# Two-layer transformer block with sparse, differential, cross and latent attention

A Trainium2 kernel in Tile, and a series of changes to it. Each change is traced through the code, then its result is given.

The kernel keeps its activations in fixed SBUF tiles (`R`, `F`, `Q`, `S`) as pairs of high and low float32r parts, and `Ring` objects hand out the scratch tiles and the eight PSUM banks `PS`. Python generators, most of them made by `pipeline`, interleave the stages of projections, attention units and the top-k search, so the order of the `next` calls is the code order of the instructions. TensorE does the matmuls and transposes into PSUM, ScalarE and VectorE evacuate and normalise, GpSimd does the powers and some elementwise work, and the sync queue moves inputs and spilled results. Tiles are reused for one purpose after another, and Tile orders each read and write of a tile by code order. What has to be right in the code is therefore which write comes in front of which read.

## The inputs

The reference program's inputs, by name, type and shape:

~~~text
x: float32 [1, 512, 1024]
mem: float32 [1, 256, 1024]
positions: int32 [1, 512]
g_mix: float32 [1, 1024]
w_in: float32 [1, 1024, 2500]
g_qa: float32 [1, 64]
g_ka: float32 [1, 64]
g_qb: float32 [1, 64]
g_kb: float32 [1, 64]
lam_q1: float32 [1, 64]
lam_k1: float32 [1, 64]
lam_q2: float32 [1, 64]
lam_k2: float32 [1, 64]
w_out: float32 [1, 1024, 1024]
g_xattn: float32 [1, 1024]
g_mem: float32 [1, 1024]
w_xq: float32 [1, 1024, 1024]
w_xk: float32 [1, 1024, 1024]
w_xv: float32 [1, 1024, 1024]
w_xo: float32 [1, 1024, 1024]
g_xq: float32 [1, 256]
g_xk: float32 [1, 256]
g_ffn: float32 [1, 1024]
w_ffn_in: float32 [1, 1024, 5632]
conv_w: float32 [1, 3, 2816]
conv_b: float32 [1, 2816]
w_ffn_out: float32 [1, 2816, 1024]
norm_g_2: float32 [1, 1024]
w_in_2: float32 [1, 1024, 7872]
b_gate_2: float32 [1, 2048]
lb_logits_2: float32 [2, 1024]
hg_norm_g_2: float32 [1, 128]
q_a_g_2: float32 [1, 384]
w_uq_2: float32 [1, 384, 1536]
kv_a_g_2: float32 [1, 256]
w_ukv_2: float32 [1, 256, 2048]
w_proj_a_2: float32 [1, 1024, 1024]
w_proj_b_2: float32 [1, 1024, 1024]
w_out_2: float32 [1, 1024, 1024]
final_norm_g_2: float32 [1024]
~~~

## The kernel

This version passes the check below. Parts that the changes do not touch are left out, as marked.

~~~python
import math
from contextlib import ExitStack
import numpy as np
import concourse.bass as bass
import concourse.tile as tile
import concourse.bacc as bacc
from concourse import mybir
from concourse.bass_utils import run_bass_kernel_spmd
F32 = mybir.dt.float32
F32R = mybir.dt.float32r
I32 = mybir.dt.int32
AF = mybir.ActivationFunctionType
OP = mybir.AluOpType
AX = mybir.AxisListType
P = 128
T = 512
NT = 4
D = 1024
KD = 8
M = 256
DFF = 2816
NF = 22
EPS = 1e-6
NEG = -1.0e30
LOWEST = -3.0e38
HIGHEST = 3.0e38
TAKEN = -3.4e38
_VEC = [("g_mix", 8), ("g_xattn", 8), ("g_mem", 8), ("g_ffn", 8), ("norm_g_2", 8), ("conv_w", 66),
        ("conv_b", 22), ("b_gate_2", 16), ("lb_logits_2", 16), ("hg_norm_g_2", 1), ("g_xq", 2),
        ("g_xk", 2), ("q_a_g_2", 3), ("kv_a_g_2", 2), ("invf", 32)]
_VOFF = {}
# ... lines 32 to 35 left out
NVEC = _o
_BC = ["g_qa", "g_ka", "g_qb", "g_kb", "lam_q1", "lam_k1", "lam_q2", "lam_k2"]
def _consts():
    c = np.zeros((P, 1152), np.float32)
    i = np.arange(P)
    c[:, 0:128] = np.eye(P, dtype=np.float32)
    c[:, 512:640] = np.where(i[None, :] > i[:, None], np.float32(NEG), np.float32(0))
    invf = np.float32(1.0) / (10000.0 ** (np.arange(0, 64, 2) / 64.0)).astype(np.float32)
    inv2 = (10000.0 ** (-np.arange(0, 64, 2) / 64.0)).astype(np.float32)
    ang = np.arange(T, dtype=np.float32)[:, None] * inv2[None, :]
    cs = np.cos(ang.astype(np.float64)).astype(np.float32).reshape(NT, P, 32).transpose(1, 0, 2)
    sn = np.sin(ang.astype(np.float64)).astype(np.float32).reshape(NT, P, 32).transpose(1, 0, 2)
    c[:, 640:896] = np.concatenate([cs, cs], -1).reshape(P, 256)
    c[:, 896:1152] = np.concatenate([-sn, sn], -1).reshape(P, 256)
    m = np.zeros((P, 256), np.int32)
    m[:, 0:128] = i[None, :] > i[:, None]
    m[:, 128:256] = (i[None, :] // 32 == i[:, None] // 32) & (i[None, :] >= i[:, None])
    return c, m, np.broadcast_to(invf[None], (P, 32))
def _body(nc, tc, ctx, d):
    TT = nc.vector.tensor_tensor
    TS = nc.vector.tensor_scalar
    STT = nc.vector.scalar_tensor_tensor
    ACT = nc.scalar.activation
    PTT = nc.gpsimd.tensor_tensor
    PTS = nc.gpsimd.tensor_scalar
    cp = ctx.enter_context(tc.tile_pool(name="cp", bufs=1))
    banks_ctx = ctx.enter_context(ExitStack())
    pp = banks_ctx.enter_context(tc.tile_pool(name="pp", bufs=1, space=bass.MemoryType.PSUM))
    R = [cp.tile([P, 2048], F32, name=f"R{i}") for i in range(12)]
    F = [cp.tile([P, 2048], F32, name=f"F{i}") for i in range(1)]
    Q = [cp.tile([P, 512], F32, name=f"Q{i}") for i in range(8)]
    S = [cp.tile([P, 512], F32, name=f"S{i}") for i in range(16)]
    WR = [cp.tile([P, 1024], F32, name=f"WR{i}") for i in range(3)]
    WH = [cp.tile([P, 1024], F32, name=f"WH{i}") for i in range(4)]
    WL = [cp.tile([P, 1024], F32, name=f"WL{i}") for i in range(4)]
    SMALL = cp.tile([P, 512], F32, name="SMALL")
    PS = [pp.tile([P, 512], F32, name=f"PS{i}") for i in range(8)]
    class Ring:
        def __init__(self, tiles):
            self.t, self.i = tiles, 0
# ... lines 76 to 80 left out
    def sm(n):
        return smalls()[:, :n]
    wr_, wh_, wl_ = Ring(WR), Ring(WH), Ring(WL)
    plin, psc, ptr, pout = Ring(PS[0:3]), Ring(PS[3:5]), Ring(PS[5:7]), Ring(PS[7:8])
    def banks(lin, sc_, tr_, out_):
# ... lines 86 to 89 left out
        assert o <= 8
    def rr(ap):
        return ap.bitcast(F32R)
    def quarters(b):
        return [b[:, i * 512:i * 512 + 512] for i in range(4)]
    def r3(ap, b):
        return ap.rearrange("p (a b) -> p a b", b=b)
    def f32(ap):
        return ap.bitcast(F32)
    cst = cp.tile([P, 640], F32, name="cst")
    identr = cp.tile([P, P], F32, name="identr")
    msk = cp.tile([P, 256], I32, name="msk")
    vec = cp.tile([P, NVEC], F32, name="vec")
    bcv = S[15]
    ones = cp.tile([P, P], F32, name="ones")
    nhalf = cp.tile([P, 64], F32, name="nhalf")
    ident = cst[:, 0:128]
    def cmask(b):
        return cst[:, 512 - 128 * b:640]
    def v_(name, k):
        return vec[:, _VOFF[name] + k:_VOFF[name] + k + 1]
    def vs_(name):
        w = dict(_VEC)[name]
        return vec[:, _VOFF[name]:_VOFF[name] + w]
    def rpow(out, x):
        n = x.shape[-1]
        PTT(out, x, nhalf[:, :n], op=OP.pow)
    def hilo(oh, ol, src, scale=None, pool=False):
        if pool:
            PTS(oh, src, scale, 0.0, op0=OP.mult, op1=OP.add)
            STT(ol, src, scale, f32(oh), op0=OP.mult, op1=OP.subtract)
        elif scale is None:
            ACT(oh, src, AF.Copy)
            TT(ol, src, f32(oh), op=OP.subtract)
        else:
            ACT(oh, src, AF.Copy, scale=scale)
            STT(ol, src, scale, f32(oh), op0=OP.mult, op1=OP.subtract)
    wturn = [0]
    wmode = ["ad", "pd"]
    def setw(*m):
        wmode[:], wturn[0] = m, 0
    def split(src, h, l, raw=None):
# ... lines 132 to 145 left out
        def __init__(self, src, nk, ncol):
            self.per = 1024 // ncol
            self.hi, self.lo = [], []
            for k0 in range(0, nk, self.per):
                n = (min(nk, k0 + self.per) - k0) * ncol
                h, l = wh_(F32R)[:, :n], wl_(F32R)[:, :n]
                split(src[:, k0 * ncol:k0 * ncol + n], h, l)
                self.hi.append(r3(h, ncol))
                self.lo.append(r3(l, ncol))
        def h(self, k, c0, n):
            return self.hi[k // self.per][:, k % self.per, c0:c0 + n]
        def l(self, k, c0, n):
            return self.lo[k // self.per][:, k % self.per, c0:c0 + n]
    def drain(g):
        for _ in g:
            pass
    def pipeline(units, order):
        n = max(len(u) for u in units)
        for i in range(len(units) + n - 1):
            for st_ in order:
                if isinstance(st_, int) and 0 <= i - st_ < len(units) and st_ < len(units[i - st_]):
                    units[i - st_][st_]()
                yield st_
# ... lines 169 to 184 left out
        def __init__(self, nk, hi, lo, n=T):
            self.nk, self.n = nk, n
            self.per = 2048 // n
            self.h = [rr(t) for t in hi]
            self.l = [rr(t) for t in lo]
        def hk(self, k):
            return self.h[k // self.per][:, (k % self.per) * self.n:(k % self.per + 1) * self.n]
        def lk(self, k):
            return self.l[k // self.per][:, (k % self.per) * self.n:(k % self.per + 1) * self.n]
# ... lines 194 to 197 left out
    def lin_tok(X, w, ps, nt, ncol, c0=0):
        s = slice(nt * P, nt * P + P)
        for k in range(X.nk):
            mm3(ps, X.hk(k)[:, s], X.lk(k)[:, s], w.h(k, c0, ncol), w.l(k, c0, ncol),
                k == 0, k == X.nk - 1)
# ... lines 203 to 216 left out
    class Stats:
        def __init__(self, accs, ring, out, pool=True):
            self.accs, self.ring, self.out, self.n, self.pool = accs, ring, out, 0, pool
        def add(self, ap):
            i = self.n % 2
            self.n += 1
            if self.n <= 2:
                ACT(self.accs[i], ap, AF.Square)
                return
            sq = self.ring()
            ACT(sq, ap, AF.Square)
            (PTT if i == 0 and self.pool else TT)(self.accs[i], self.accs[i], sq, op=OP.add)
        def finish(self, wide=True):
            ps = ptr()
            TT(self.accs[0], self.accs[0], self.accs[1], op=OP.add)
            for n in range(NT):
                nc.tensor.matmul(ps[:, n:n + 1], self.accs[0][:, n * P:(n + 1) * P], ones[:, 0:1],
                                 start=True, stop=True)
            m, r = kp(NT), kp(NT)
            TS(m, ps[:, 0:NT], 1.0 / D, EPS, op0=OP.mult, op1=OP.add)
            rpow(r, m)
            if wide:
                bcast_rows(r, self.out, self.ring())
            return m, r
    keep = cp.tile([P, 512], F32, name="keep")
    kq = [0]
    def kp(n):
        kq[0] += n
        return keep[:, kq[0] - n:kq[0]]
    pos = cp.tile([P, NT], I32, name="pos")
# ... lines 247 to 250 left out
    X = Act(KD, R[0:2], R[2:4])
# ... lines 252 to 282 left out
    TWO_PI = 2 * math.pi
# ... lines 284 to 286 left out
    MAGIC = 12582912.0
    LIM = 3.1415925
# ... lines 289 to 331 left out
    def rope_bank(ps, H, nt0, tab, mul=None, nn=2):
        C, S_ = tab
# ... lines 334 to 353 left out
    def head_ss(ps, H, nn=2):
# ... lines 355 to 359 left out
        return s_
    def bc_tok(ap, nt0, H):
        return ap[:, nt0:nt0 + 2].unsqueeze(2).to_broadcast([P, 2, H])
    def tr(out, in_):
        nc.tensor.transpose(out, in_, ident)
    def trr(out, in_):
        nc.tensor.transpose(rr(out), in_, rr(identr))
    def dup(ap):
        n = ap.shape[1]
        return ap.unsqueeze(2).to_broadcast([P, n, 2, 64])
    class Chunk:
        def __init__(self, src, ncol, mid, fin=None, X=X):
            self.src, self.ncol, self.mid, self.fin, self.X = src, ncol, mid, fin, X
        def lin(self, j):
# ... lines 374 to 378 left out
            return ps
        def units(self):
            us = []
            for j in range(2):
                v = {}
                def lin(j=j, v=v):
                    v["ps"] = self.lin(j)
                def mid(j=j, v=v):
                    v["o"] = self.mid(v["ps"], j * 2)
                def fin(j=j, v=v):
                    self.fin(v["o"], j * 2)
                us.append([lin, mid] + ([fin] if self.fin else []))
            return us
    st0 = {}
    def first_units():
        pss = [psc(), psc(), plin(), plin()]
        ys = [t[:, 0:N0] for t in [S[14], S[6]] + quarters(F[0])[2:4]]
        def lin():
            for k in range(KD):
                for n in range(NT):
                    s_ = slice(n * P, n * P + P)
                    mm3(pss[n][:, 0:N0], X.hk(k)[:, s_], X.lk(k)[:, s_], *w0[k], k == 0, k == KD - 1)
            for n in range(NT):
                ACT(ys[n], pss[n][:, 0:N0], AF.Copy)
        us = []
        for n in range(NT):
            v = {}
            def mid(n=n, v=v):
                v["k"] = keys_mid(ys[n], n)
                v["q"] = stack_mid(ys[n][:, 196:N0], n, st0["tab_i"], 1)
            def fin(n=n, v=v):
                keys_fin(v["k"], n)
                pt = ptr()
                for h in range(4):
                    trr(pt[:, h * P:(h + 1) * P], v["q"][0][:, h])
                ACT(qi[:, :, n * P:(n + 1) * P], r3(pt, P), AF.Copy)
            us.append([lin if n == 0 else lambda: None, mid, fin])
        return us
# ... lines 417 to 455 left out
    def stack_fin(hl, nt0, dst):
        for hp in range(2):
            pt = ptr()
            for hh in range(2):
                for nn in range(2):
                    trr(pt[:, (hh * 2 + nn) * P:(hh * 2 + nn + 1) * P], hl[nn][:, hp * 2 + hh])
            ACT(dst[:, hp * 2:hp * 2 + 2, nt0 * P:nt0 * P + 256],
                pt.rearrange("p (h c) -> p h c", h=2), AF.Copy)
# ... lines 464 to 485 left out
        def __init__(self, b):
            self.b = [rr(t).rearrange("p (s k c) -> p s k c", s=2, k=2) for t in b]
        def hk(self, k):
            return self.b[k // 2][:, 0, k % 2]
        def lk(self, k):
            return self.b[k // 2][:, 1, k % 2]
# ... lines 492 to 504 left out
    class Diff:
        def __init__(self, hf, blk):
            self.hf = hf
            self.kb = rr(blk[0]).rearrange("p (s c) -> p s c", s=4)
            self.qb = rr(blk[1]).rearrange("p (s c) -> p s c", s=4)
            self.vb = rr(blk[2]).rearrange("p (j h s c) -> p j h s c", j=4, h=2, s=2)
            self.qs = kp(16)
        def chunks(self):
            def k_mid(ps, nt0):
                rs, t = sm(8), sm(8)
                head_scale(ps, nt0, rs)
                TS(t, rs, 8.0, None, op0=OP.mult)
                return rope_bank(ps, 4, nt0, st0["tab_kb"], t)
            def q_mid(ps, nt0):
                head_scale(ps, nt0, self.qs[:, nt0 * 4:nt0 * 4 + 8].rearrange("p (n h) -> p n h", n=2), True)
                return rope_bank(ps, 4, nt0, st0["tab_qb"])
            def v_mid(ps, nt0):
                for nn in range(2):
                    n = nt0 + nn
                    src = ps[:, nn * 256:nn * 256 + 256].rearrange("p (h c) -> p h c", h=2)
                    hilo(self.vb[:, n, :, 0], self.vb[:, n, :, 1], src, st0["r"][:, n:n + 1])
            c = self.hf * 3
            return [Chunk(d["w_inc"][c], 256, k_mid, lambda o, nt0: pair_fin(o, nt0, self.kb)),
                    Chunk(d["w_inc"][c + 1], 256, q_mid, lambda o, nt0: pair_fin(o, nt0, self.qb)),
                    Chunk(d["w_inc"][c + 2], 256, v_mid)]
        def units(self, order, fring, rring, out):
            us = []
            for b in order:
                us += self.pair(b, fring, rring, out)
            return us
        def pair(self, b, fring, rring, out):
            hf, kb, qb, vb, qs = self.hf, self.kb, self.qb, self.vb, self.qs
            N = P * (b + 1)
# ... lines 538 to 577 left out
            def stage_d():
# ... lines 579 to 584 left out
                for hh in range(2):
                    ACT(on[:, 256 + hh * P:256 + (hh + 1) * P], on[:, hh * P:(hh + 1) * P], AF.Square,
                        accum_out=ssq[:, hh:hh + 1])
                ACT(q1, v["s1"][:, :, 0], AF.Square, scale=math.sqrt(EPS) / om)
                for hh in range(2):
                    TS(t[:, hh:hh + 1], ssq[:, hh:hh + 1], 1.0 / (128 * om * om), q1[:, hh:hh + 1],
                       op0=OP.mult, op1=OP.add)
                rpow(rs, t)
                for hh in range(2):
                    ACT(on[:, hh * P:(hh + 1) * P], on[:, hh * P:(hh + 1) * P], AF.Copy, scale=rs[:, hh:hh + 1])
                v["on"] = on
            def stage_e():
                on = v["on"]
                pt = ptr()
                for hh in range(2):
                    tr(pt[:, hh * P:(hh + 1) * P], on[:, hh * P:(hh + 1) * P])
                o = Ob.b[hf][:, :, :, b * P:(b + 1) * P]
                hilo(o[:, 0], o[:, 1], r3(pt[:, 0:256], P))
            def st(f, *a):
                return lambda: f(*a)
            return [[st(stage_a, 0), st(stage_b, 0), st(stage_c, 0)],
                    [st(stage_a, 1), st(stage_b, 1), st(stage_c, 1), stage_d, stage_e]]
    qa = [rr(t).rearrange("p (h c) -> p h c", h=4) for t in (R[8], R[9])]
    qas = kp(32).rearrange("p (n h) -> p n h", n=NT)
    def qa_chunk(g):
        def mid(ps, nt0):
            head_scale(ps, nt0, qas[:, nt0:nt0 + 2, g * 4:g * 4 + 4], True)
            return stack_mid(ps, nt0, st0["tab_qa"])
        return Chunk(d["w_inc"][6 + g], 256, mid, lambda hl, nt0: stack_fin(hl, nt0, qa[g]))
    df0, df1 = Diff(0, R[8:11]), Diff(1, [R[7], R[11], R[6]])
    stream = first_units()
    for c in df0.chunks() + df1.chunks() + [qa_chunk(0), qa_chunk(1)]:
        stream += c.units()
    LIN, MID, FIN = 0, 1, 2
    setw("ad")
    proj = pipeline(stream, (LIN, FIN, MID, None, "end"))
    next(proj)
    m0, r0 = st.finish(wide=False)
    m64 = kp(NT)
    TS(m64, m0, 64 * EPS, None, op0=OP.mult)
    mep = kp(NT)
    TS(mep, m0, EPS, None, op0=OP.mult)
    rsq = kp(NT)
    TT(rsq, r0, r0, op=OP.mult)
    st0.update(r=r0, rsq=rsq, m64=m64, mep=mep)
# ... lines 630 to 637 left out
    st0["tab_qa"] = rope_table([0], 1, tabs[4][:, :256], tabs[4][:, 256:])
    lam = kp(2)
    lt = sA()
    for j in range(2):
# ... lines 642 to 647 left out
    LINIT = 0.8 - 0.6 * math.exp(-0.3 * 0)
# ... lines 649 to 657 left out
    def index():
        for b in range(1, 4):
            N = P * (b + 1)
            for h in range(4):
                ps = psc()[:, :N]
                for j in range(2):
                    nc.tensor.matmul(ps, qi[:, h, b * P:(b + 1) * P], rr(ki[j])[:, :N], start=j == 0, stop=j == 1)
                rl = sB_idx()[:, :N]
                ACT(rl, ps, AF.Relu)
# ... lines 667 to 671 left out
            nc.vector.copy_predicated(sc[b][:, b * P:N], msk[:, 0:128], low)
    best = kp(16)
    best = Ring([best[:, 0:8], best[:, 8:16]])
    def topk():
        for b in range(1, 4):
# ... lines 677 to 682 left out
                yield
            TS(sc[b], sc[b], TAKEN, NEG, op0=OP.is_gt, op1=OP.mult)
            chosen.append(b)
    chosen = [0]
    for i, _ in enumerate(index()):
        next(proj)
        if i == 11:
            steps(proj, "end")
    tk, paced = topk(), False
    turn = [0]
    def tick():
        turn[0] += 1
        if turn[0] % 8 == 0 or turn[0] > 60:
            next(tk, None)
    for _ in range(5):
        next(proj)
        next(tk)
    for _ in range(16):
        next(tk)
    paced = True
    banks(3, 2, 2, 1)
    plin.t, psc.t = PS[1:4], [PS[0], PS[4]]
    sAr.t, sAr.i = Q[0:2], 0
    for _ in pipeline(df0.units((3, 2, 1, 0), Ring(S[12:16] + quarters(F[0])[2:4]), Ring(Q[4:8]), pout),
                      (0, 3, 2, 1, 4)):
        next(proj, None)
        tick()
    drain(proj)
    setw("ad")
    Oa = Act(4, R[0:1], R[1:2])
    banks(2, 2, 2, 2)
    poA, poB = Ring(pout.t[0:1]), Ring(pout.t[1:2])
    fD, rD = Ring(S[0:4] + quarters(F[0])), Ring(Q[4:8])
    def dsa_unit(g, b):
        N = P * (b + 1)
        mask = cmask(0) if b == 0 else sc[b]
        v = {}
        def stage_a():
# ... lines 721 to 723 left out
            for q2 in range(2):
                pss = []
                for hh in range(2):
                    ps = psc()[:, :N]
                    for j in range(2):
                        nc.tensor.matmul(ps, qa[g][:, q2 * 2 + hh, b * P:(b + 1) * P], rr(ka[j])[:, :N],
                                         start=j == 0, stop=j == 1)
                    pss.append(ps)
                dst = [v["s"][q2 * 2 + hh][:, :N] for hh in range(2)]
                s2 = su[:, q2 * 2:q2 * 2 + 2]
# ... lines 734 to 737 left out
        def stage_b():
            po = poB()[:, 0:256]
            def pv(j, ph, pl):
                for par in range(2):
                    mm3(po, va[:, j, par], va[:, j, 2 + par], ph[:, par * 256:par * 256 + 256],
                        pl[:, par * 256:par * 256 + 256], j == 0 and par == 0, j == b and par == 1)
            last = None
            for j in range(b + 1):
                pt = ptr()
                for par in range(2):
                    for pr in range(2):
                        i = par * 2 + pr
                        tr(pt[:, i * P:(i + 1) * P], v["s"][pr * 2 + par][:, j * P:(j + 1) * P])
                ph, pl = rD(F32R), rD(F32R)
                hilo(ph, pl, pt)
                if last:
                    pv(*last)
                last = j, ph, pl
            pv(*last)
            dh = r3(Oa.h[0], T)[:, g * 2:g * 2 + 2, b * P:(b + 1) * P]
            dl = r3(Oa.l[0], T)[:, g * 2:g * 2 + 2, b * P:(b + 1) * P]
            hilo(dh, dl, r3(po, P))
        return [stage_a, stage_b]
    MX = Act(KD, R[2:3], R[3:4], n=M)
    mts = []
    for c in range(2):
        mt_ = wr_()
        mts.append(mt_)
        nc.sync.dma_start(mt_, d["memT"][:, c * 1024:(c + 1) * 1024])
        for k in range(4 * c, 4 * c + 4):
            hilo(MX.hk(k), MX.lk(k), mt_[:, (k % 4) * M:(k % 4 + 1) * M], v_("g_mem", k))
        ACT(mt_, mt_, AF.Square)
    mm_, rm, mme, ggx = kp(2), kp(2), kp(2), kp(2)
    TT(ggx, vs_("g_xq"), vs_("g_xk"), op=OP.mult)
    mring = Ring(S[8:11])
    def mem_stats():
        pt = ptr()
        for mt in range(2):
            for k in range(KD):
                c_ = slice((k % 4) * M + mt * P, (k % 4) * M + mt * P + P)
                nc.tensor.matmul(pt[:, mt:mt + 1], mts[k // 4][:, c_], ones[:, 0:1], start=k == 0, stop=k == KD - 1)
        TS(mm_, pt[:, 0:2], 1.0 / D, EPS, op0=OP.mult, op1=OP.add)
        rpow(rm, mm_)
        TS(mme, mm_, EPS, None, op0=OP.mult)
    mem_stats()
    def mem_units(h):
        v = {}
        def lin(name):
            w = W(d[name][h], KD, 256)
            v[name] = ps = plin()
            for mt in range(2):
                lin_tok(MX, w, ps[:, mt * 256:mt * 256 + 256], mt, 256)
        def k_mid():
            ps = v["w_xk"]
            s_ = sm(2)
            kn = v["kn"] = mring()
            for mt in range(2):
                ACT(kn[:, mt * 256:mt * 256 + 256], ps[:, mt * 256:mt * 256 + 256], AF.Square,
                    accum_out=s_[:, mt:mt + 1])
            t = sm(2)
            STT(t, s_, 1.0 / 256, mme, op0=OP.mult, op1=OP.add)
            rk = sm(2)
            rpow(rk, t)
            for mt in range(2):
                ACT(kn[:, mt * 256:mt * 256 + 256], ps[:, mt * 256:mt * 256 + 256], AF.Copy, scale=rk[:, mt:mt + 1])
        def k_fin():
            kn = v["kn"]
            pt = ptr()
            for dt in range(2):
                for mt in range(2):
                    tr(pt[:, (dt * 2 + mt) * P:(dt * 2 + mt + 1) * P],
                       kn[:, mt * 256 + dt * P:mt * 256 + dt * P + P])
            kf = mring()
            for dt in range(2):
                ACT(kf[:, dt * 256:dt * 256 + 256], pt[:, dt * 256:dt * 256 + 256], AF.Copy, scale=ggx[:, dt:dt + 1])
            nc.sync.dma_start(d["kv"][h][:, 0:512], kf)
        def v_mid():
            ps = v["w_xv"]
            vf = mring()
            for mt in range(2):
                ACT(vf[:, mt * 256:mt * 256 + 256], ps[:, mt * 256:mt * 256 + 256], AF.Copy, scale=rm[:, mt:mt + 1])
            nc.sync.dma_start(d["kv"][h][:, 512:1024], vf)
        return [[lambda: lin("w_xk"), k_mid, k_fin], [lambda: lin("w_xv"), v_mid]]
    dsa = pipeline([[]] * 2 + [dsa_unit(g, b) for b in range(4) for g in range(2)], (0, None, 1, None, None))
    mem = pipeline([u for h in range(4) for u in mem_units(h)], (LIN, None, FIN, MID, None))
    for _ in pipeline(df1.units((3, 2, 1, 0), Ring(S[11:16]), Ring(Q[0:2]), poA), (0, 3, 2, 1, 4)):
        next(dsa, None)
        next(mem, None)
        tick()
    drain(dsa)
    drain(mem)
    setw("ap")
    class Join:
        nk = 8
        def __init__(self, a, b):
            self.a, self.b = a, b
        def hk(self, k):
            return self.a.hk(k) if k < 4 else self.b.hk(k - 4)
        def lk(self, k):
            return self.a.lk(k) if k < 4 else self.b.lk(k - 4)
    O = Join(Oa, Ob)
    banks(3, 2, 2, 1)
    hT = quarters(F[0]) + S[0:4]
    for k in range(KD):
        nc.sync.dma_start(hT[k], d["xT"][:, k * T:(k + 1) * T])
    st = Stats(S[4:6], Ring([S[6], S[15]]), None)
    def residual_lin(Xo, wname, st, gname, Xn, ks=None):
        for c in range(4):
            w = W(d[wname][c], KD, 256)
            for jj in range(2):
                j = c * 2 + jj
                ps = plin()
                lin_feat(Xo, w, jj * P, ps, ks)
                TT(hT[j], ps, hT[j], op=OP.add)
                hilo(Xn.hk(j), Xn.lk(j), hT[j], v_(gname, j))
                st.add(hT[j])
        return Xn
    X1 = residual_lin(O, "w_out", st, "g_xattn", Act(KD, R[8:10], [R[11], R[7]]), [4, 5, 0, 1, 6, 7, 2, 3])
    m1, r1 = st.finish(wide=False)
    qx = Act(KD, R[0:2], R[2:4])
    qsx = kp(16)
    m256 = kp(NT)
    TS(m256, m1, 256 * EPS, None, op0=OP.mult)
    sC = Ring(S[7:11])
    def xq(h):
        w = W(d["w_xq"][h], KD, 256)
        sq = [sC(), sC()]
        for dt in range(2):
            ps = plin()
            lin_feat(X1, w, dt * P, ps)
            hilo(qx.hk(h * 2 + dt), qx.lk(h * 2 + dt), ps)
            ACT(sq[dt], ps, AF.Square)
        PTT(sq[0], sq[0], sq[1], op=OP.add)
        return sq[0]
    def xq_stats(h, sq):
        pt = ptr()
        for n in range(NT):
            nc.tensor.matmul(pt[:, n:n + 1], sq[:, n * P:(n + 1) * P], ones[:, 0:1], start=True, stop=True)
        t = sm(NT)
        TT(t, pt[:, 0:NT], m256, op=OP.add)
        rpow(qsx[:, h * 4:h * 4 + 4], t)
    O2 = Act(KD, [R[4], R[10]], R[5:7])
    pr_ = Ring(S[11:15])
    ptr_s, kvr = Ring(Q[4:8]), Ring(S[4:7] + S[15:16])
    def load_kv(h, j):
        src = kvr()
        nc.sync.dma_start(src, d["kv"][h][:, j * 512:j * 512 + 512])
        hl = [rr(t) for t in Q[2 * j:2 * j + 2]]
        hilo(hl[0], hl[1], src)
        return hl
    def xattn(h):
        v = {"P": []}
        def stage_q():
            v["sq"] = xq(h)
            v["k"] = load_kv(h, 0)
        def scores(np_):
            kvs = v["k"]
            ps = psc()
            for nn in range(2):
                n = np_ * 2 + nn
                for dt in range(2):
                    s_ = slice(n * P, n * P + P)
                    mm3(ps[:, nn * 256:nn * 256 + 256], qx.hk(h * 2 + dt)[:, s_], qx.lk(h * 2 + dt)[:, s_],
                        kvs[0][:, dt * 256:dt * 256 + 256], kvs[1][:, dt * 256:dt * 256 + 256],
                        dt == 0, dt == 1)
            mx, nb, su, ri = sm(2), sm(2), sm(2), sm(2)
            nc.vector.tensor_reduce(mx, r3(ps, 256), axis=AX.X, op=OP.max)
            scl = qsx[:, h * 4 + np_ * 2:h * 4 + np_ * 2 + 2]
            STT(nb, mx, -1.0, scl, op0=OP.mult, op1=OP.mult)
            pt_ = pr_()
            v["P"].append(pt_)
            for nn in range(2):
                ACT(pt_[:, nn * 256:nn * 256 + 256], ps[:, nn * 256:nn * 256 + 256], AF.Exp,
                    scale=scl[:, nn:nn + 1], bias=nb[:, nn:nn + 1], accum_out=su[:, nn:nn + 1])
            nc.vector.reciprocal(ri, su)
            for nn in range(2):
                PTS(pt_[:, nn * 256:nn * 256 + 256], pt_[:, nn * 256:nn * 256 + 256], ri[:, nn:nn + 1], 0.0,
                    op0=OP.mult, op1=OP.add)
        def stage_a():
            xq_stats(h, v["sq"])
            for np_ in range(2):
                scores(np_)
        def stage_b():
            v["v"] = load_kv(h, 1)
            v["p"] = []
            for mt in range(2):
                pt = ptr()
                for n in range(NT):
                    o = (n % 2) * 256 + mt * P
                    tr(pt[:, n * P:(n + 1) * P], v["P"][n // 2][:, o:o + P])
                ph, pl = ptr_s(F32R), ptr_s(F32R)
                hilo(ph, pl, pt)
                v["p"].append((ph, pl))
        def stage_c():
            kvs, phl = v["v"], v["p"]
            for dt in range(2):
                ps = plin()
                for mt in range(2):
                    s_ = slice(mt * 256 + dt * P, mt * 256 + dt * P + P)
                    mm3(ps, kvs[0][:, s_], kvs[1][:, s_], phl[mt][0], phl[mt][1], mt == 0, mt == 1)
                hilo(O2.hk(h * 2 + dt), O2.lk(h * 2 + dt), ps)
        return [stage_q, stage_a, stage_b, stage_c]
    drain(pipeline([xattn(h) for h in range(4)], (1, 0, 3, 2)))
    rb2 = S[15]
    st = Stats(S[4:6], Ring([S[6], S[14]]), rb2)
    X2 = residual_lin(O2, "w_xo", st, "g_ffn", Act(KD, R[8:10], [R[11], R[7]]))
    st.finish()
    setw("ad", "pd")
    sG = Ring(S[7:13])
    GELU_C = math.sqrt(2.0 / math.pi)
    rb3 = S[14]
    st = Stats(S[4:6], Ring([S[6], S[13]]), rb3)
    X3 = Act(KD, R[8:10], R[10:12])
    for half in range(2):
        G = Act(11, R[0:3], R[3:6])
        for i in range(11):
            f = half * 11 + i
            w = W(d["w_fi"][f], KD, 256)
            pa = plin()
            lin_feat(X2, w, 0, pa)
            a = sG()
# ... lines 959 to 963 left out
            u = sG()
            ACT(u, c, AF.Square)
            PTS(u, u, 0.044715, 1.0, op0=OP.mult, op1=OP.add)
            PTT(u, u, c, op=OP.mult)
            th = sG()
            ACT(th, u, AF.Tanh, scale=GELU_C)
            STT(th, th, 1.0, c, op0=OP.add, op1=OP.mult)
            pg = plin()
            lin_feat(X2, w, P, pg)
            g = th
            STT(g, pg, 0.5, th, op0=OP.mult, op1=OP.mult)
            hilo(G.hk(i), G.lk(i), g)
        for j in range(KD):
            w = W(d["w_fo"][half * KD + j], 11, P)
            ps = plin()
            lin_feat(G, w, 0, ps)
            t = sG()
# ... lines 981 to 983 left out
            else:
                TT(hT[j], hT[j], t, op=OP.add)
                hilo(X3.hk(j), X3.lk(j), hT[j], v_("norm_g_2", j))
                st.add(hT[j])
    nc.sync.dma_start(S[15], d["cst"][:, 640:1152])
    tab2 = (S[15][:, 0:256].rearrange("p (n d c) -> p n d c", n=NT, d=1),
            S[15][:, 256:512].rearrange("p (n d c) -> p n d c", n=NT, d=1))
    hb = kp(16)
    TS(hb, vs_("b_gate_2"), 0.5, None, op0=OP.mult)
    hg = kp(1)
    TS(hg, vs_("hg_norm_g_2"), 0.5, None, op0=OP.mult)
    l0 = vec[:, _VOFF["lb_logits_2"]:_VOFF["lb_logits_2"] + 8]
    l1 = vec[:, _VOFF["lb_logits_2"] + 8:_VOFF["lb_logits_2"] + 16]
    mx = sm(8)
    e = sm(16)
    TT(mx, l0, l1, op=OP.max)
    TT(e[:, 0:8], l0, mx, op=OP.subtract)
    TT(e[:, 8:16], l1, mx, op=OP.subtract)
    ACT(e, e, AF.Exp)
    den, lb, fA, fB = sm(8), sm(8), kp(8), kp(8)
    TT(den, e[:, 0:8], e[:, 8:16], op=OP.add)
    nc.vector.reciprocal(den, den)
    TT(lb, e[:, 0:8], den, op=OP.mult)
    TS(fA, lb, 0.5, 0.5, op0=OP.mult, op1=OP.add)
    TS(fB, lb, -0.5, 0.5, op0=OP.mult, op1=OP.add)
    cqS = [r3(S[7 + k], P) for k in range(3)]
    cvS = [S[12 + n // 2][:, (n % 2) * 256:(n % 2) * 256 + 256] for n in range(NT)]
    ssq = sm(8)
    qsc = kp(NT)
    kpe = Q[0:2]
    sX = Ring(S[10:12])
    PTr = Ring(quarters(R[6]))
    def swap_rope(src, t1, t2, nt0, nn, H, tab):
        C, S_ = tab
        def tb(tb_, lo, hi):
            return tb_[:, nt0:nt0 + nn, :, lo:hi].to_broadcast([P, nn, H, hi - lo]) if H > 1 \
                else tb_[:, nt0:nt0 + nn, :, lo:hi]
        TT(t1, src, tb(C, 0, 64), op=OP.mult)
        TT(t2[:, :, :, 0:32], src[:, :, :, 32:64], tb(S_, 0, 32), op=OP.mult)
        TT(t2[:, :, :, 32:64], src[:, :, :, 0:32], tb(S_, 32, 64), op=OP.mult)
    def latent_mid0(ps, nt0):
        jk = sX()
        for nn in range(2):
            ACT(jk[:, nn * 256:nn * 256 + 256], ps[:, nn * 256:nn * 256 + 256], AF.Square,
                accum_out=ssq[:, nt0 + nn:nt0 + nn + 1])
        for k in range(2):
            nc.vector.tensor_copy(cqS[k][:, nt0:nt0 + 2], r3(ps, 256)[:, :, k * P:(k + 1) * P])
    def latent_mid1(ps, nt0):
        jk = sX()
        for nn in range(2):
            ACT(jk[:, nn * 128:nn * 128 + 128], ps[:, nn * 256:nn * 256 + 128], AF.Square,
                accum_out=ssq[:, 4 + nt0 + nn:5 + nt0 + nn])
        nc.vector.tensor_copy(cqS[2][:, nt0:nt0 + 2], r3(ps, 256)[:, :, 0:128])
        t = sX()
# ... lines 1038 to 1047 left out
        kl = kk[:, 256:512].rearrange("p (n d c) -> p n d c", n=2, d=2)
        ACT(kh, dup(o), AF.Copy)
        TT(kl, dup(o), f32(kh), op=OP.subtract)
        return kk
    def latent_fin1(kk, nt0):
        pt = ptr()
        for j in range(2):
            for nn in range(2):
                trr(pt[:, (j * 2 + nn) * P:(j * 2 + nn + 1) * P], kk[:, j * 256 + nn * P:j * 256 + nn * P + P])
        for j in range(2):
            ACT(rr(kpe[j])[:, nt0 * P:nt0 * P + 256], pt[:, j * 256:j * 256 + 256], AF.Copy)
        if nt0 == 0:
            return
        t = sm(NT)
        TT(t, ssq[:, 0:4], ssq[:, 4:8], op=OP.add)
        m192 = sm(NT)
        TS(m192, m3, 192 * EPS, None, op0=OP.mult)
        STT(t, t, 0.5, m192, op0=OP.mult, op1=OP.add)
        rpow(t, t)
        ACT(qsc, t, AF.Copy, scale=-1.0)
        for k in range(3):
            pt = ptr()
            for n in range(NT):
                tr(pt[:, n * P:(n + 1) * P], cqS[k][:, n])
            hilo(cqT.hk(k), cqT.lk(k), pt, v_("q_a_g_2", k))
    def latent_mid2(ps, nt0):
        jk = sX()
        s_, t = sm(2), sm(2)
        for nn in range(2):
            ACT(jk[:, nn * 256:nn * 256 + 256], ps[:, nn * 256:nn * 256 + 256], AF.Square,
                accum_out=s_[:, nn:nn + 1])
        STT(t, s_, 1.0 / 256, me[:, nt0:nt0 + 2], op0=OP.mult, op1=OP.add)
        rk = sm(2)
        rpow(rk, t)
        for nn in range(2):
            ACT(cvS[nt0 + nn], ps[:, nn * 256:nn * 256 + 256], AF.Copy, scale=rk[:, nn:nn + 1])
    def latent_fin2(_, nt0):
        if nt0 == 0:
            return
        for k in range(2):
            pt = ptr()
            for n in range(NT):
                tr(pt[:, n * P:(n + 1) * P], cvS[n][:, k * P:(k + 1) * P])
            hilo(cvT.hk(k), cvT.lk(k), pt, v_("kv_a_g_2", k))
    cqT = Act(3, R[0:1], R[1:2])
    cvT = Act(2, [R[2][:, 0:1024]], [R[2][:, 1024:2048]])
    latent = pipeline([u for c in (Chunk(d["w_m2"], 256, latent_mid2, latent_fin2, X3),
                                   Chunk(d["w_m0"], 256, latent_mid0, None, X3),
                                   Chunk(d["w_m1"], 192, latent_mid1, latent_fin1, X3)) for u in c.units()],
                      (LIN, FIN, MID, "end"))
    next(latent)
    m3, rt3 = st.finish()
    me = kp(NT)
    TS(me, m3, EPS, None, op0=OP.mult)
    for _ in range(4):
        steps(latent, "end")
    sH = Ring([S[4], S[5], S[6]])
    for n in range(NT):
        for c in range(2):
            pt = ptr()
            for k in range(4):
                tr(pt[:, k * P:(k + 1) * P], hT[c * 4 + k][:, n * P:(n + 1) * P])
            o = sH()
            ACT(o, pt, AF.Copy)
            nc.sync.dma_start(d["h3"][n][:, c * 512:(c + 1) * 512], o)
        steps(latent, "end")
    drain(latent)
    setw("ad", "pd")
    tails = [R[0][:, 1536:2048], R[1][:, 1536:2048]]
    qkr = Ring([R[3], R[4], R[5], R[7]])
    PT = rr(R[6]).rearrange("p (j s c) -> p j s c", j=4, s=2)
    qpr, zr, vr = Ring(Q[2:4] + tails), Ring(S[0:4]), Ring(Q[4:8])
    sM, sP = Ring(S[4:8]), Ring(S[8:12])
    def double_silu(X, w, c0, dst, tmp):
        ps = plin()
        lin_feat(X, w, c0, ps)
        y = tmp()
        TT(y, ps, rb3, op=OP.mult)
        t = tmp()
        ACT(t, y, AF.Tanh, scale=0.5)
        STT(dst, t, 1.0, y, op0=OP.add, op1=OP.mult)
    class Mla:
        def __init__(self, g):
            self.g = g
# ... lines 1132 to 1173 left out
        def head(self):
            return [self.q_nope, self.q_rope if self.g % 2 == 0 else lambda: next(gt), self.k_nope, self.q_rope_T]
# ... lines 1176 to 1178 left out
        def unit(self, hh, b):
            g = self.g
            v = {}
            def stage_a():
                qn, kn, qp = self.qn, self.kn, self.qp
                N = P * (b + 1)
# ... lines 1185 to 1194 left out
            def stage_b():
                N = P * (b + 1)
# ... lines 1197 to 1249 left out
    p2 = ctx.enter_context(tc.tile_pool(name="p2", bufs=1, space=bass.MemoryType.PSUM))
    PS = [p2.tile([P, 512], F32, name=f"PT{i}") for i in range(4)]
    plin.t, ptr.t, pout.t = PS[0:2], PS[2:3], PS[3:4]
    pairs = Ring([p2.tile([P, 1024], F32, name=f"PU{i}") for i in range(2)])
# ... lines 1254 to 1269 left out
    NQ = 352
    DTS = kp(32)
    Vs = {}
    class Head:
        def __init__(self, h):
            self.h, self.p, self.hh = h, h // 2, h % 2
        def values(self):
            w = W(d["w_hv"][self.p], KD, 256)
            V = Vr(F32R).rearrange("p (n h s c) -> p n h s c", n=NT, h=2, s=2)
# ... lines 1279 to 1283 left out
        def bc32(self, a):
            return a.unsqueeze(2).to_broadcast([P, 16, 32])
# ... lines 1286 to 1353 left out
        def scores(self):
            X, Y = self.X, self.Y
# ... lines 1356 to 1419 left out
    YB, YA = Act(KD, [R[0], R[2]], [R[4], R[7]]), Act(KD, [R[1], R[3]], [R[5], R[6]])
    MG = Act(KD, R[8:10], R[10:12])
# ... lines 1422 to 1469 left out
    def first_use(j, g, ps):
        STT(m1[j], g, 1.0, ps, op0=OP.add, op1=OP.mult)
# ... lines 1472 to 1494 left out
    for n in range(NT):
# ... lines 1496 to 1499 left out
        for i, (c, o, m) in enumerate(pieces):
# ... lines 1501 to 1507 left out
            STT(xc, ps, 0.5, xc, op0=OP.mult, op1=OP.add)
            ACT(sj()[:, :m], xc, AF.Square, accum_out=so[:, n, i:i + 1])
            if i == 0:
                TS(t, so[:, n, 0:1], 1.0 / D, EPS, op0=OP.mult, op1=OP.add)
            else:
                t0, t = t, sm(1)
                STT(t, so[:, n, i:i + 1], 1.0 / D, t0, op0=OP.mult, op1=OP.add)
            if n == NT - 1 and i == 0:
                TT(xc, xc, fng[0], op=OP.mult)
        r = sm(1)
        rpow(r, t)
        for i, (c, o, m) in enumerate(pieces):
            xc = x[c][:, o:o + m]
            if n == NT - 1 and i == 0:
                ACT(xc, xc, AF.Copy, scale=r)
            else:
                STT(xc, xc, r, fng[c][:, o:o + m], op0=OP.mult, op1=OP.mult)
            nc.sync.dma_start(d["out"][n * P:(n + 1) * P, c * 512 + o:c * 512 + o + m], xc)
def _prep(i):
    f = {k: np.asarray(v) for k, v in i.items()}
    a = {}
    def lay(x):
        n = x.shape[0] // P
        return np.ascontiguousarray(x.reshape(n, P, -1).transpose(1, 0, 2).reshape(P, -1))
    x = f["x"][0]
    a["xT"] = lay(np.ascontiguousarray(x.T))
    a["memT"] = lay(np.ascontiguousarray(f["mem"][0].T))
    a["pos"] = np.ascontiguousarray(f["positions"][0].reshape(NT, P).T)
    a["cst"], a["msk"], invf = _consts()
    cols = []
    for n, w in _VEC:
        cols.append(invf if n == "invf" else f[n].reshape(w, P).T)
    a["vec"] = np.ascontiguousarray(np.concatenate(cols, 1))
    a["bcv"] = np.ascontiguousarray(np.broadcast_to(np.concatenate([f[n].reshape(-1) for n in _BC])[None], (P, 512)))
    a["fng"] = np.ascontiguousarray(np.broadcast_to(f["final_norm_g_2"][None], (P, D)))
    def chunks(w, w_=256):
        return np.ascontiguousarray(np.stack([lay(w[:, c:c + w_]) for c in range(0, w.shape[1], w_)]))
    w = f["w_in"][0]
    q_a, k_a, v_a, q_i, k_i, w_i, q_b, k_b, v_b = np.split(w, np.cumsum([512, 64, 64, 256, 64, 4, 512, 512])[:].tolist(), 1)
    a["w_in0"] = lay(np.concatenate([k_a, k_i, v_a, w_i, q_i], 1))
    a["w_inc"] = np.ascontiguousarray(np.stack(
        [lay(x) for x in (k_b[:, :256], q_b[:, :256], v_b[:, :256], k_b[:, 256:], q_b[:, 256:], v_b[:, 256:],
                          q_a[:, :256], q_a[:, 256:])]))
    for n in ("w_out", "w_xq", "w_xk", "w_xv", "w_xo"):
        a[n] = chunks(f[n][0])
    w = f["w_ffn_in"][0]
    a["w_fi"] = np.ascontiguousarray(np.stack(
        [lay(np.concatenate([w[:, i * P:(i + 1) * P], w[:, DFF + i * P:DFF + (i + 1) * P]], 1))
         for i in range(NF)]))
    w = f["w_ffn_out"][0]
    a["w_fo"] = np.ascontiguousarray(np.stack(
        [lay(w[h * 1408:(h + 1) * 1408, j * P:(j + 1) * P]) for h in range(2) for j in range(KD)]))
    w = f["w_in_2"][0]
    hq, hf, hi, hz, cq, ckv, kr, mz, gl = np.split(w, np.cumsum([1024] * 4 + [384, 256, 64, 1024]).tolist(), 1)
    a["w_m0"] = lay(cq[:, :256])
    a["w_m1"] = lay(np.concatenate([cq[:, 256:], kr], 1))
    a["w_m2"] = lay(ckv)
    a["w_mz"], a["w_gl"] = chunks(mz), chunks(gl, 128)
    a["w_hv"] = chunks(hi)
    a["w_hg"], a["w_hq"], a["w_hz"] = chunks(hf, 128), chunks(hq, 128), chunks(hz, 128)
# ... lines 1568 to 1579 left out
def kernel(**inputs):
    a = _prep(inputs)
    nc = bacc.Bacc("TRN2", target_bir_lowering=False, num_devices=1)
    d = {n: nc.dram_tensor(n + "_d", v.shape, mybir.dt.from_np(v.dtype), kind="ExternalInput").ap()
         for n, v in a.items()}
    d["kv"] = nc.dram_tensor("kv_d", (4, P, 1024), F32, kind="Internal").ap()
    for n, sh in (("h3", (NT, P, D)), ("ya", (4, P, T)), ("yb", (KD, 2, P, T)), ("gate", (16, P, T))):
        d[n] = nc.dram_tensor(n + "_d", sh, F32, kind="Internal").ap()
    d["out"] = nc.dram_tensor("out_d", (T, D), F32, kind="ExternalOutput").ap()
# ... lines 1589 to 1594 left out
~~~

## The check

Each version is built for the chip and then run in the instruction-level simulator with its race detector on. The run must end, and the outputs must be finite and agree with the reference within bounds. A version can fail by a data race (a PSUM bank conflict among them), a semaphore race, a deadlock, NaN or inf, wrong values, a read of memory that it has not written, or a refusal by the build. The simulator fills memory that was never written with NaN and refuses most reads of bytes that still belong to an earlier tile. Tile gives a tile its slot at its first write; tiles of one tag take their slots in the order in which the code first writes them, while other ready work may be reordered; a deadlock over slots is found when the kernel is built.

## Change 1, to the kernel above

~~~diff
--- before.py
+++ after.py
@@ -613,7 +613,8 @@
         return Chunk(d["w_inc"][6 + g], 256, mid, lambda hl, nt0: stack_fin(hl, nt0, qa[g]))
     df0, df1 = Diff(0, R[8:11]), Diff(1, [R[7], R[11], R[6]])
     stream = first_units()
-    for c in df0.chunks() + df1.chunks() + [qa_chunk(0), qa_chunk(1)]:
+    ch1 = df1.chunks()
+    for c in df0.chunks() + ch1[:2] + [qa_chunk(0), qa_chunk(1), ch1[2]]:
         stream += c.units()
     LIN, MID, FIN = 0, 1, 2
     setw("ad")
@@ -692,7 +693,7 @@
     turn = [0]
     def tick():
         turn[0] += 1
-        if turn[0] % 8 == 0 or turn[0] > 60:
+        if turn[0] % 5 == 0 or turn[0] > 60:
             next(tk, None)
     for _ in range(5):
         next(proj)
@@ -759,26 +760,27 @@
             hilo(dh, dl, r3(po, P))
         return [stage_a, stage_b]
     MX = Act(KD, R[2:3], R[3:4], n=M)
-    mts = []
+    mms = kp(2)
     for c in range(2):
         mt_ = wr_()
-        mts.append(mt_)
+        nc.sync.dma_start(mt_, d["memN"][:, c * 1024:(c + 1) * 1024])
+        ACT(mt_, mt_, AF.Square, accum_out=mms[:, c:c + 1])
+    for c in range(2):
+        mt_ = wr_()
         nc.sync.dma_start(mt_, d["memT"][:, c * 1024:(c + 1) * 1024])
         for k in range(4 * c, 4 * c + 4):
             hilo(MX.hk(k), MX.lk(k), mt_[:, (k % 4) * M:(k % 4 + 1) * M], v_("g_mem", k))
-        ACT(mt_, mt_, AF.Square)
     mm_, rm, mme, ggx = kp(2), kp(2), kp(2), kp(2)
     TT(ggx, vs_("g_xq"), vs_("g_xk"), op=OP.mult)
     mring = Ring(S[8:11])
     def mem_stats():
-        pt = ptr()
-        for mt in range(2):
-            for k in range(KD):
-                c_ = slice((k % 4) * M + mt * P, (k % 4) * M + mt * P + P)
-                nc.tensor.matmul(pt[:, mt:mt + 1], mts[k // 4][:, c_], ones[:, 0:1], start=k == 0, stop=k == KD - 1)
-        TS(mm_, pt[:, 0:2], 1.0 / D, EPS, op0=OP.mult, op1=OP.add)
+        TS(mm_, mms, 1.0 / D, EPS, op0=OP.mult, op1=OP.add)
         rpow(rm, mm_)
         TS(mme, mm_, EPS, None, op0=OP.mult)
+    for c in range(2):
+        mt_ = wr_()
+        nc.sync.dma_start(mt_, d["memN"][:, c * 1024:(c + 1) * 1024])
+        ACT(mt_, mt_, AF.Square, accum_out=mms[:, c:c + 1])
     mem_stats()
     def mem_units(h):
         v = {}
@@ -1532,6 +1534,7 @@
     x = f["x"][0]
     a["xT"] = lay(np.ascontiguousarray(x.T))
     a["memT"] = lay(np.ascontiguousarray(f["mem"][0].T))
+    a["memN"] = lay(f["mem"][0])
     a["pos"] = np.ascontiguousarray(f["positions"][0].reshape(NT, P).T)
     a["cst"], a["msk"], invf = _consts()
     cols = []
~~~

The change moves the last `df1` chunk behind the two `qa_chunk` projections, has `tick` advance `topk` at every fifth turn, and takes the memory statistics from `memN` rows squared into `mms`, in two identical loops. Two things are to be checked: whether `stack_fin` writes `R[8]` and `R[9]` only after the last `df0` reads of them, and whether `mms` holds each token's sum of squares exactly once.

`first_units()` gives stream units 0 to 3, `df0` has 4 to 9 and `ch1[:2]` has 10 to 13, so `qa_chunk(0)` starts at unit 14. `proj` yields five times a step with FIN second, so the `fin` of unit u runs in call 5(u+2)+2 of `next(proj)`. The `df0` loop also makes five calls a step. Its unit 0 is block 3, whose queries, tokens 384 to 511, come from the `fin` of stream unit 7, call 47. Its unit 7, block 0, reaches the same stage 35 calls later, after at least 82.

Call 82 is the `fin` of unit 14. `qa[0]` is `R[8]`, and `stack_fin` with `nt0` 0 fills columns 0 to 255 of all four 512-column slots, the slots of `df0.kb`. Tile follows code order, so block 0 reads `qa` data as keys.

`lay` puts token c·128+p in row p of half c. `accum_out` replaces its column, as `k_mid` needs with its unzeroed `sm(2)`, so the second loop stores equal sums and `mms` holds. Rows 0 to 127 attend with wrong keys.

Verdict: it gives wrong values.

Result: the version gave wrong values.

~~~text
output 0 (1, 512, 1024): relative error 6.487e-01 (under 2e-2 is asked for); farthest at (0, 90, 508): -20.716716766357422 for 21.759706497192383
~~~

## Change 2, to the kernel above

~~~diff
--- before.py
+++ after.py
@@ -787,6 +787,8 @@
             v[name] = ps = plin()
             for mt in range(2):
                 lin_tok(MX, w, ps[:, mt * 256:mt * 256 + 256], mt, 256)
+            if h == 0 and name == "w_xk":
+                mem_stats()
         def k_mid():
             ps = v["w_xk"]
             s_ = sm(2)
@@ -826,7 +828,6 @@
         tick()
     drain(dsa)
     drain(mem)
-    setw("ap")
     class Join:
         nk = 8
         def __init__(self, a, b):
@@ -1063,8 +1064,7 @@
         m192 = sm(NT)
         TS(m192, m3, 192 * EPS, None, op0=OP.mult)
         STT(t, t, 0.5, m192, op0=OP.mult, op1=OP.add)
-        rpow(t, t)
-        ACT(qsc, t, AF.Copy, scale=-1.0)
+        rpow(qsc, t)
         for k in range(3):
             pt = ptr()
             for n in range(NT):
@@ -1091,9 +1091,9 @@
             hilo(cvT.hk(k), cvT.lk(k), pt, v_("kv_a_g_2", k))
     cqT = Act(3, R[0:1], R[1:2])
     cvT = Act(2, [R[2][:, 0:1024]], [R[2][:, 1024:2048]])
-    latent = pipeline([u for c in (Chunk(d["w_m2"], 256, latent_mid2, latent_fin2, X3),
-                                   Chunk(d["w_m0"], 256, latent_mid0, None, X3),
-                                   Chunk(d["w_m1"], 192, latent_mid1, latent_fin1, X3)) for u in c.units()],
+    latent = pipeline([u for c in (Chunk(d["w_m0"], 256, latent_mid0, None, X3),
+                                   Chunk(d["w_m1"], 192, latent_mid1, latent_fin1, X3),
+                                   Chunk(d["w_m2"], 256, latent_mid2, latent_fin2, X3)) for u in c.units()],
                       (LIN, FIN, MID, "end"))
     next(latent)
     m3, rt3 = st.finish()
~~~

The change calls `mem_stats` again inside the first `w_xk` `lin`, drops `setw("ap")`, writes `qsc` directly with `rpow`, and runs the `w_m2` chunk last in `latent`. Two things are to be checked: whether the `mts` tiles still hold the squared `memT` when that second call reads them, and whether every reader of `qsc` expects the sign that `rpow` gives.

`mts` keeps two of the three `WR` tiles, taken in succession by `wr_()`. The first `lin` builds `W(d[name][h], KD, 256)` before it calls `mem_stats`. There `per` is 4, so two 1024-column pieces are staged, each a DRAM slice passed to `split` with no `raw` tile. The raw ring hands out its third tile and then `mts[0]`, which now holds weights.

The second `mem_stats` reads `mts[k // 4]`, so k 0 to 3 add raw weights where 512 squared features belong. All those bytes are written, so nothing stops the run. `rm` and `mme` are replaced ahead of the first `k_mid`, and `v_mid` scales every value row by the wrong `rm`.

`ACT(qsc, t, AF.Copy, scale=-1.0)` stored a negative factor. `rpow` is `pow` of a positive sum, so `qsc` becomes positive. The diff alters no reader of `qsc`, so each gets the opposite sign. This is a second fault, met later, because `latent` runs long after `mem`. The outputs are wrong.

Verdict: it gives wrong values.

Result: the version gave wrong values.

~~~text
output 0 (1, 512, 1024): relative error 4.083e-01 (under 2e-2 is asked for); farthest at (0, 357, 961): -4.327960014343262 for 11.312359809875488
~~~

## Change 3, to the kernel above

~~~diff
--- before.py
+++ after.py
@@ -692,7 +692,7 @@
     turn = [0]
     def tick():
         turn[0] += 1
-        if turn[0] % 8 == 0 or turn[0] > 60:
+        if turn[0] % 3 == 0 or turn[0] > 60:
             next(tk, None)
     for _ in range(5):
         next(proj)
@@ -759,26 +759,23 @@
             hilo(dh, dl, r3(po, P))
         return [stage_a, stage_b]
     MX = Act(KD, R[2:3], R[3:4], n=M)
-    mts = []
+    mms = kp(2)
     for c in range(2):
         mt_ = wr_()
-        mts.append(mt_)
         nc.sync.dma_start(mt_, d["memT"][:, c * 1024:(c + 1) * 1024])
         for k in range(4 * c, 4 * c + 4):
             hilo(MX.hk(k), MX.lk(k), mt_[:, (k % 4) * M:(k % 4 + 1) * M], v_("g_mem", k))
-        ACT(mt_, mt_, AF.Square)
     mm_, rm, mme, ggx = kp(2), kp(2), kp(2), kp(2)
     TT(ggx, vs_("g_xq"), vs_("g_xk"), op=OP.mult)
     mring = Ring(S[8:11])
     def mem_stats():
-        pt = ptr()
-        for mt in range(2):
-            for k in range(KD):
-                c_ = slice((k % 4) * M + mt * P, (k % 4) * M + mt * P + P)
-                nc.tensor.matmul(pt[:, mt:mt + 1], mts[k // 4][:, c_], ones[:, 0:1], start=k == 0, stop=k == KD - 1)
-        TS(mm_, pt[:, 0:2], 1.0 / D, EPS, op0=OP.mult, op1=OP.add)
+        TS(mm_, mms, 1.0 / D, EPS, op0=OP.mult, op1=OP.add)
         rpow(rm, mm_)
         TS(mme, mm_, EPS, None, op0=OP.mult)
+    for c in range(2):
+        mt_ = wr_()
+        nc.sync.dma_start(mt_, d["memN"][:, c * 1024:(c + 1) * 1024])
+        ACT(mt_, mt_, AF.Square, accum_out=mms[:, c:c + 1])
     mem_stats()
     def mem_units(h):
         v = {}
@@ -852,7 +849,9 @@
                 hilo(Xn.hk(j), Xn.lk(j), hT[j], v_(gname, j))
                 st.add(hT[j])
         return Xn
+    plin.t = PS[0:5]
     X1 = residual_lin(O, "w_out", st, "g_xattn", Act(KD, R[8:10], [R[11], R[7]]), [4, 5, 0, 1, 6, 7, 2, 3])
+    plin.t, plin.i = PS[0:3], 0
     m1, r1 = st.finish(wide=False)
     qx = Act(KD, R[0:2], R[2:4])
     qsx = kp(16)
@@ -938,6 +937,7 @@
                 hilo(O2.hk(h * 2 + dt), O2.lk(h * 2 + dt), ps)
         return [stage_q, stage_a, stage_b, stage_c]
     drain(pipeline([xattn(h) for h in range(4)], (1, 0, 3, 2)))
+    plin.t = PS[0:5] + PS[7:8]
     rb2 = S[15]
     st = Stats(S[4:6], Ring([S[6], S[14]]), rb2)
     X2 = residual_lin(O2, "w_xo", st, "g_ffn", Act(KD, R[8:10], [R[11], R[7]]))
@@ -1006,6 +1006,7 @@
     TT(lb, e[:, 0:8], den, op=OP.mult)
     TS(fA, lb, 0.5, 0.5, op0=OP.mult, op1=OP.add)
     TS(fB, lb, -0.5, 0.5, op0=OP.mult, op1=OP.add)
+    plin.t, plin.i = PS[0:3], 0
     cqS = [r3(S[7 + k], P) for k in range(3)]
     cvS = [S[12 + n // 2][:, (n % 2) * 256:(n % 2) * 256 + 256] for n in range(NT)]
     ssq = sm(8)
@@ -1532,6 +1533,7 @@
     x = f["x"][0]
     a["xT"] = lay(np.ascontiguousarray(x.T))
     a["memT"] = lay(np.ascontiguousarray(f["mem"][0].T))
+    a["memN"] = lay(f["mem"][0])
     a["pos"] = np.ascontiguousarray(f["positions"][0].reshape(NT, P).T)
     a["cst"], a["msk"], invf = _consts()
     cols = []
~~~

The change takes the memory statistics from `memN` rows squared into `mms`, has `tick` advance `topk` at every third turn, and widens `plin` to more PSUM banks around both `residual_lin` calls and the feed-forward. Two things are to be checked: whether column `mt` of `mms` sums the tokens that `mem_stats` assigns to it, and whether the banks `plin` borrows hold no result still awaited by another ring.

`lay(f["mem"][0])` makes two halves of 1024 columns, and row p of half c is token c·128+p. `ACT(mt_, mt_, AF.Square, accum_out=mms[:, c:c + 1])` sums that token's 1024 squares. `mem_stats` turns column mt into `rm` and `mme`, and `k_mid` and `v_mid` apply column mt to `lin_tok` output of tokens mt·128 onward. The loop stands before the `mem_stats()` call. Its second `wr_()` returns to the first `memT` tile, whose `hilo` reads come earlier in code, so Tile holds the load behind them. The column assignment is right.

After `banks(3, 2, 2, 1)`, `PS[3]` and `PS[4]` belong to `psc` and `PS[7]` to `pout`. The first widening follows `drain(dsa)` and `drain(mem)`. In `residual_lin` each `ps` is consumed by `TT(hT[j], ps, hT[j], op=OP.add)` before the next `plin()`, and `plin` is back on `PS[0:3]` before `scores` calls `psc()`.

The second widening follows the drained `xattn` pipeline. The `ptr` bank of `finish` is `PS[5]` or `PS[6]`, outside the borrowed set, and the reset precedes `latent`. No awaited result is overwritten.

Verdict: it passes the check.

Result: the version passed the check.

## Change 4, on top of change 3

~~~diff
--- before.py
+++ after.py
@@ -613,7 +613,8 @@
         return Chunk(d["w_inc"][6 + g], 256, mid, lambda hl, nt0: stack_fin(hl, nt0, qa[g]))
     df0, df1 = Diff(0, R[8:11]), Diff(1, [R[7], R[11], R[6]])
     stream = first_units()
-    for c in df0.chunks() + df1.chunks() + [qa_chunk(0), qa_chunk(1)]:
+    ch1 = df1.chunks()
+    for c in df0.chunks() + ch1[:2] + [qa_chunk(0), qa_chunk(1), ch1[2]]:
         stream += c.units()
     LIN, MID, FIN = 0, 1, 2
     setw("ad")
@@ -692,7 +693,7 @@
     turn = [0]
     def tick():
         turn[0] += 1
-        if turn[0] % 3 == 0 or turn[0] > 60:
+        if turn[0] % 5 == 0 or turn[0] > 60:
             next(tk, None)
     for _ in range(5):
         next(proj)
@@ -772,10 +773,6 @@
         TS(mm_, mms, 1.0 / D, EPS, op0=OP.mult, op1=OP.add)
         rpow(rm, mm_)
         TS(mme, mm_, EPS, None, op0=OP.mult)
-    for c in range(2):
-        mt_ = wr_()
-        nc.sync.dma_start(mt_, d["memN"][:, c * 1024:(c + 1) * 1024])
-        ACT(mt_, mt_, AF.Square, accum_out=mms[:, c:c + 1])
     mem_stats()
     def mem_units(h):
         v = {}
@@ -849,9 +846,7 @@
                 hilo(Xn.hk(j), Xn.lk(j), hT[j], v_(gname, j))
                 st.add(hT[j])
         return Xn
-    plin.t = PS[0:5]
     X1 = residual_lin(O, "w_out", st, "g_xattn", Act(KD, R[8:10], [R[11], R[7]]), [4, 5, 0, 1, 6, 7, 2, 3])
-    plin.t, plin.i = PS[0:3], 0
     m1, r1 = st.finish(wide=False)
     qx = Act(KD, R[0:2], R[2:4])
     qsx = kp(16)
@@ -937,7 +932,6 @@
                 hilo(O2.hk(h * 2 + dt), O2.lk(h * 2 + dt), ps)
         return [stage_q, stage_a, stage_b, stage_c]
     drain(pipeline([xattn(h) for h in range(4)], (1, 0, 3, 2)))
-    plin.t = PS[0:5] + PS[7:8]
     rb2 = S[15]
     st = Stats(S[4:6], Ring([S[6], S[14]]), rb2)
     X2 = residual_lin(O2, "w_xo", st, "g_ffn", Act(KD, R[8:10], [R[11], R[7]]))
@@ -1006,7 +1000,6 @@
     TT(lb, e[:, 0:8], den, op=OP.mult)
     TS(fA, lb, 0.5, 0.5, op0=OP.mult, op1=OP.add)
     TS(fB, lb, -0.5, 0.5, op0=OP.mult, op1=OP.add)
-    plin.t, plin.i = PS[0:3], 0
     cqS = [r3(S[7 + k], P) for k in range(3)]
     cvS = [S[12 + n // 2][:, (n % 2) * 256:(n % 2) * 256 + 256] for n in range(NT)]
     ssq = sm(8)
~~~

The change moves the last `df1` chunk behind the two `qa_chunk` projections, has `tick` advance `topk` at every fifth turn, removes the `memN` loop before `mem_stats`, and returns `plin` to three banks throughout. Two things are to be checked: whether `stack_fin` writes `R[8]` and `R[9]` only after the last `df0` reads of them, and whether `mms` is written before `mem_stats` reads it.

`qa_chunk(0)` now starts at stream unit 14, and the `fin` of unit u runs in call 5(u+2)+2 of `next(proj)`, here call 82. Block 3 of `df0` needs the query `fin` of unit 7, call 47. Block 0's second unit comes seven steps of five calls later, after at least 82. So `stack_fin` has put `qa[0]` over columns 0 to 255 of each `R[8]` slot before block 0 reads its keys there. That is a fault of values: the bytes are written, so the run goes on past it.

`mms = kp(2)` advances `kq` by two and returns two fresh columns of `keep`; `kp` writes nothing. The removed loop filled them through `accum_out=mms[:, c:c + 1]`. What remains of `mms` is the operand in `TS(mm_, mms, 1.0 / D, EPS, op0=OP.mult, op1=OP.add)`.

`mem_stats()` is called directly, so this `TS` reads two columns of `keep` that nothing has filled. The run stops there, before any output can be compared. On a chip the columns would hold leftovers, and `rm` and `mme` would be meaningless.

Verdict: it reads memory that it has not written, or goes out of bounds.

Result: the version read memory that it had not written, or went out of bounds.

~~~text
RuntimeError: Attempt to read data for sbuf tensor keep_124 (id: 61) accessed memory that's uninitialized
~~~
